# A change to a kernel

A Trainium2 kernel in raw Bass. Each change is traced through the code before it is run; then its result is given, and at the end why.

## The inputs

From the reference program:

~~~python
D_MODEL = 2048
BATCH = 1
SEQ = 256
DEPTH = 1
Q_BLOCK = 128
SWA_HEADS = 8
SWA_KV_HEADS = 2
SWA_HEAD_DIM = 64
SWA_WINDOW = 128
SB_HEADS = 4
SB_HEAD_DIM = 128
NSA_HEADS = 8
NSA_KV_HEADS = 2
NSA_HEAD_DIM = 64
CMP_BLOCK = 32
CMP_STRIDE = 16
CMP_HIDDEN = 256
SEL_BLOCK = 64
SEL_TOPK = 8
NSA_WINDOW = 512
D_FF = -(-8 * D_MODEL // (3 * 256)) * 256
NEG = -1e30
SEL_FORCE = 1e9
RMS_EPS = 1e-6
IN_SPLITS = (
    SWA_HEADS * SWA_HEAD_DIM, SWA_KV_HEADS * SWA_HEAD_DIM, SWA_KV_HEADS * SWA_HEAD_DIM,
    SB_HEADS * SB_HEAD_DIM, SB_HEADS * SB_HEAD_DIM, SB_HEADS * SB_HEAD_DIM,
    NSA_HEADS * NSA_HEAD_DIM,
    NSA_KV_HEADS * NSA_HEAD_DIM, NSA_KV_HEADS * NSA_HEAD_DIM,
    NSA_KV_HEADS * NSA_HEAD_DIM, NSA_KV_HEADS * NSA_HEAD_DIM,
    NSA_KV_HEADS * NSA_HEAD_DIM, NSA_KV_HEADS * NSA_HEAD_DIM,
    3 * NSA_HEADS,
    3 * D_MODEL,
)
N_IN = sum(IN_SPLITS)
kernel_name = "hybrid_swa_stickbreak_nsa_block"
_drawn_inputs = setup_inputs
def setup_inputs(seed: int = 0) -> dict:
    key = jax.random.key(seed)
    ks = jax.random.split(key, 20)
    f32 = jnp.float32
    def nrm(k, shape, fan_in):
        return jax.random.normal(k, shape, f32) * (fan_in ** -0.5)
    def gain(k, shape):
        return 1.0 + 0.02 * jax.random.normal(k, shape, f32)
    cmp_in = CMP_BLOCK * NSA_HEAD_DIM
    w_a = SWA_HEADS * SWA_HEAD_DIM
    w_b = SB_HEADS * SB_HEAD_DIM
    w_c = NSA_HEADS * NSA_HEAD_DIM
    return {
        "x": jax.random.normal(ks[0], (BATCH, SEQ, D_MODEL), f32),
        "norm_mix": gain(ks[1], (DEPTH, D_MODEL)),
        "w_in": nrm(ks[2], (DEPTH, D_MODEL, N_IN), D_MODEL),
        "swa_sinks": 0.5 * jax.random.normal(ks[3], (DEPTH, SWA_HEADS), f32),
        "cmp_pe_k": 0.1 * jax.random.normal(ks[4], (DEPTH, CMP_BLOCK, NSA_HEAD_DIM), f32),
        "cmp_w1_k": nrm(ks[5], (DEPTH, cmp_in, CMP_HIDDEN), cmp_in),
        "cmp_w2_k": nrm(ks[6], (DEPTH, CMP_HIDDEN, NSA_HEAD_DIM), CMP_HIDDEN),
        "cmp_pe_v": 0.1 * jax.random.normal(ks[7], (DEPTH, CMP_BLOCK, NSA_HEAD_DIM), f32),
        "cmp_w1_v": nrm(ks[8], (DEPTH, cmp_in, CMP_HIDDEN), cmp_in),
        "cmp_w2_v": nrm(ks[9], (DEPTH, CMP_HIDDEN, NSA_HEAD_DIM), CMP_HIDDEN),
        "w_branch_swa": nrm(ks[10], (DEPTH, w_a, D_MODEL), w_a),
        "w_branch_sb": nrm(ks[11], (DEPTH, w_b, D_MODEL), w_b),
        "w_branch_nsa": nrm(ks[12], (DEPTH, w_c, D_MODEL), w_c),
        "w_out": nrm(ks[13], (DEPTH, D_MODEL, D_MODEL), D_MODEL),
        "norm_ffn": gain(ks[14], (DEPTH, D_MODEL)),
        "w_gate": nrm(ks[15], (DEPTH, D_MODEL, D_FF), D_MODEL),
        "w_up": nrm(ks[16], (DEPTH, D_MODEL, D_FF), D_MODEL),
        "w_down": nrm(ks[17], (DEPTH, D_FF, D_MODEL), D_FF),
        "norm_final": gain(ks[18], (D_MODEL,)),
    }
def setup_inputs(seed=0):
    import zlib
    import numpy as np
    out = dict(_drawn_inputs(seed))
    spreads = {}
    factors = {'norm_mix': 4.566,
     'swa_sinks': 21.219,
     'cmp_pe_k': 8.0,
     'cmp_pe_v': 2.958,
     'norm_ffn': 4.038,
     'norm_final': 8.078}
    for name, (base, spread) in spreads.items():
        noise = np.random.default_rng([zlib.crc32(name.encode()), seed]).standard_normal(out[name].shape)
        drawn = base * np.exp(spread * noise) if base else spread * noise
        out[name] = jnp.asarray(drawn.astype(out[name].dtype))
    for name, factor in factors.items():
        out[name] = (out[name] * factor).astype(out[name].dtype)
    return out
~~~

## The kernel

This version passes the check below. Parts that the changes do not touch are left out, as marked.

~~~python
from contextlib import ExitStack
import concourse.bass as bass
from concourse import mybir
F32 = mybir.dt.float32
F32R = mybir.dt.float32r
ALU = mybir.AluOpType
ACT = mybir.ActivationFunctionType
AX_X = mybir.AxisListType.X
P = 128
TT = 2
S = TT * P
D = 2048
KD = D // P
W = 512
NC_D = D // W
FF = 5632
KF = FF // P
NC_F = FF // W
HD = 64
HEADS = 8
PAIRS = HEADS // 2
SB_HEADS = 4
N_CMP = 15
NP_CMP = 16
MLP_W = 256
EPS = 1e-6
NEG = -1.0e35
SCALE = 0.125
SB_SCALE = float(128) ** -0.5
QA, KA, VA = 0, 512, 640
QB, KB, VB = 768, 1280, 1792
QC, KCMP, VCMP, KSEL, VSEL, KWIN, VWIN = 2304, 2816, 2944, 3072, 3200, 3328, 3456
GC, NGC = 3584, 24
GATES = 3608
N_PROJ = GATES
WQ = 480
UK = 2
RING = 4
UPC = KD // UK
N_QKV = -(-N_PROJ // WQ)
U_MIX = N_QKV * UPC
U_OUT = U_MIX + 12 * UPC + 12 * 2
U_FFN = U_OUT + NC_D * UPC
LAG = 3
Q4 = W // 2
HALVES = ((0, 6), (6, NC_F))
KH = 4 * max(b - a for a, b in HALVES)
SEVEN = (0, 1, 2, 4, 5, 7)
GATE_SEVEN = (3, 5)
GATES_BY_SEVENS = (7, 8, 9, 10, 11)
GATE_SUMS_SLOT = 56
DOWN_SEVEN = ((1, 4, 6, 9), (2, 5, 7))
DOWN_COLS = ((1, 2, 3), (1, 2))
SIG = 6
LINE = 512
MOVING, STATIONARY = 128, 192
X_PIECES = [(0, W // 2), (W // 2, W)] + [(_c * W, (_c + 1) * W) for _c in range(1, NC_D)]
GATE_COL = [GATES + 2 * D, GATES, GATES + D]
# ... lines 59 to 71 left out
MIX = mix_plan()
CHUNKS = [("qkv", c, c * UPC, UPC) for c in range(N_QKV)]
CHUNKS += [(k, i, u, {"gate": UPC, "branch": 2}[k]) for k, i, u in MIX]
CHUNKS += [("out", c, U_OUT + c * UPC, UPC) for c in range(NC_D)]
Q_FFN = len(CHUNKS)
def ffn_plan():
    plan = []
    for h, (a, b) in enumerate(HALVES):
        for i in range(a, b):
            g, up = ([(what, i, j) for j in range(UPC)] for what in ("gate", "up"))
            plan += g[0:5] if i == a else [last[4], g[0], g[1], g[2], last[5], last[6], last[7], g[3], g[4]]
            plan += [up[0], g[5], g[6], up[1], g[7], up[2], up[3]]
            last = up
        d = [[("down", (h, c), j) for j in range(2 * (b - a))] for c in range(NC_D)]
        plan += [d[0][0], last[4], d[0][1], last[5], d[0][2], last[6], last[7]] + d[0][3:] + d[1] + d[2] + d[3]
    return plan
FFN = ffn_plan()
U_END = U_FFN + len(FFN)
AT = {entry: U_FFN + n for n, entry in enumerate(FFN)}
GATE_END = {AT["gate", i, UPC - 1]: i for i in range(NC_F)}
GATE_END_0 = AT["gate", 0, UPC - 1]
UP_END = {AT["up", i, UPC - 1]: i for i in range(NC_F)}
ACT_T_AT = {AT[("down", (h, 0), 5) if i == b - 1 else ("gate", i + 1, 5)]: i
            for h, (a, b) in enumerate(HALVES) for i in range(a, b)}
ACT_LO_AT = {v if i + 1 in (b for _, b in HALVES) else v + LAG: i for v, i in ACT_T_AT.items()}
KD_H = [2 * (b - a) for a, b in HALVES]
DOWN_END = {AT["down", (h, c), KD_H[h] - 1]: (h, c) for h in range(2) for c in range(NC_D)}
LAST_DOWN = (1, NC_D - 1)
LAST_BANK = 6
CHUNK_OF = {}
# ... lines 102 to 104 left out
def gate_by_sevens(q):
    return q < Q_FFN and CHUNKS[q][0] == "gate" and CHUNKS[q][1] in GATES_BY_SEVENS
def by_sevens(h, c):
    return c in DOWN_COLS[h]
def folded(h, c):
    return sum((g, b) <= (h, c) for g in range(2) for b in DOWN_COLS[g])
def is_seven(u):
    if U_MIX <= u < U_OUT:
        q, j = CHUNK_OF[u]
        return gate_by_sevens(q) and j in GATE_SEVEN
    if not U_FFN <= u < U_END:
        return False
    what, i, j = FFN[u - U_FFN]
    if what == "down":
        return by_sevens(*i) and j in DOWN_SEVEN[i[0]]
    return what == "up" and j in SEVEN
SEVENS = [u for u in range(U_MIX, U_END) if is_seven(u)]
N_SEVEN = {u: n for n, u in enumerate(SEVENS)}
GATE_MID = {u + GATE_SEVEN[-1]: q for q, (_, _, u, _) in enumerate(CHUNKS) if gate_by_sevens(q)}
GATE_SUM_AT = {U_MIX + GATE_SUMS_SLOT + 3 * n: n for n in range(len(GATE_SEVEN))}
DOWN_MID = {AT["down", (h, c), DOWN_SEVEN[h][-1]]: (h, c) for h in range(2) for c in DOWN_COLS[h]}
ACT_SUM_AT = {AT["down", (0, 0), 3 + 2 * n]: (0, n) for n in range(4)}
ACT_SUM_AT.update({AT["down", (1, c), j]: (1, n) for n, (c, j) in enumerate([(0, 4), (0, 7), (1, 1)])})
def act_sums(h, n):
    return h * len(DOWN_SEVEN[0]) + n
def half_of(i):
    return next(h for h, (a, b) in enumerate(HALVES) if a <= i < b)
MLP_AT = [4, 6]
MLP_PIECE = 4
N_PIECE = KD // MLP_PIECE
BRANCH_END = {i: u + 1 for k, i, u in MIX if k == "branch"}
CMP = 8
N_SOFT = 13
def soft(i):
    if i < CMP:
        return ("sel", "win")[i % 2], i // 2
    return ("cmp", None) if i == CMP else ("swa", i - CMP - 1)
def soft_slot(i):
    return 9 + 3 * i if i <= CMP else 12 + 3 * i
SOFT_AT = {soft_slot(i): i for i in range(N_SOFT)}
PROBS_T_AT = {soft_slot(i) + 5: i for i in range(N_SOFT)}
VALUES_AT = {soft_slot(i) + 6: i for i in range(N_SOFT)}
PREP = [(0, "c", KCMP, 0), (1, "c", VCMP, 1), (2, "q", QC, 0), (3, "q", QC, 1), (4, "k", KSEL, 0), (5, "k", KWIN, 1),
        (34, "q", QA, 0), (35, "q", QA, 1), (36, "k", KA, 0),
        (50, "sq", QB, 0), (51, "sq", QB, 1), (52, "sk", KB, 0), (53, "sk", KB, 1)]
PREP_AT = {p[0]: n for n, p in enumerate(PREP)}
NSA_GATES_SLOT = 3
DVE_OUT = [(NC_D - 1, 0), (0, NC_D - 1)]
ACT_OUT = [(1, 2), (1, 2)]
def stick_slot(h, step):
    return 76 + 6 * h + step
STICK = {}
# ... lines 157 to 159 left out
def merge_T_at(m):
    return BRANCH_END[2 * NC_D + m] + LAG
def out_T_at(m):
    return U_OUT + (m + 1) * UPC - 1 + LAG
def evac_engine(q):
    return "act" if CHUNKS[q][0] == "gate" and not gate_by_sevens(q) else "dve"
def gates_folded(q):
    return sum(gate_by_sevens(p) for p in range(q + 1))
def evac_count(q):
    return sum(evac_engine(r) == evac_engine(q) for r in range(q + 1))
def width(u):
    return min(WQ, N_PROJ - u // UPC * WQ) if u < U_MIX else W
def landed(u):
    units = range(u % RING, u + 1, RING)
    twice = [v for v in units if v in CHUNK_OF and CHUNKS[CHUNK_OF[v][0]][0] == "branch"
             and CHUNKS[CHUNK_OF[v][0]][1] < 2 * NC_D]
    return 16 * (len(units) + len(twice))
def slope(h):
    return 2.0 ** -(h + 1)
def head(pr, a):
    return pr + PAIRS * a
def build_layer(nc, x_in, norm_mix, w_in, sinks, pe_k, w1_k, w2_k, pe_v, w1_v, w2_v,
                w_br_a, w_br_b, w_br_c, w_out, norm_ffn, w_gate, w_up, w_down, norm_final, out):
    ctx = ExitStack()
    with ctx:
        top = [nc.sbuf_base + (MOVING - nc.sbuf_base) % LINE]
        def at(name, shape, offset, dt=F32):
            return nc.alloc_sbuf_tensor_at(name, [P] + shape, dt, offset=offset)
        def place(name, shape, dt=F32):
            n = 4
            for s in shape:
                n *= s
            n = (n + 31) // 32 * 32
            t = at(name, shape, top[0], dt)
            top[0] += n
            assert top[0] <= nc.sbuf_top, name
            return t
# ... lines 197 to 205 left out
        X = place("x", [TT, D])
        def next_line(phase):
            top[0] += (phase - top[0]) % LINE
# ... lines 209 to 245 left out
        def follow_on(name, shape, dt=F32):
            n = 4
            for d in shape:
                n *= d
            t = at(name, shape, span[0], dt)
            span[0] += n
            assert span[0] <= mid, name
            return t
# ... lines 254 to 288 left out
        def sum_buffer(u):
            return t_sum if u >= U_FFN else gate_t_sum
        def ext_buffer(u):
            e = N_SEVEN[u] % 2
            return ext_hi[:, e, :, :], gate_ext_lo[:, :, :] if u < U_FFN and e == 1 else ext_lo[:, e, :, :]
# ... lines 294 to 311 left out
        bank = [ctx.enter_context(nc.psum_tensor(f"bank{i}", [P, W], F32)) for i in range(8)]
        def sem(name):
            return ctx.enter_context(nc.semaphore(name))
# ... lines 315 to 323 left out
        ident_ready = sem("ident_ready")
        first_hT = sem("first_hT_block")
        gains_full = sem("gains_full")
        gains_ready = sem("gains_ready")
        t_full = sem("transposes_full")
        t_hi = sem("transposed_hi")
        t_lo = sem("transposed_lo")
        squares = sem("squares")
# ... lines 332 to 405 left out
        def link(eng, name, ins):
            steps[name] += 1
            ins.then_inc(step_sem[name], 1)
            eng.wait_ge(step_sem[name], steps[name])
        def blocks(w):
            return w.rearrange("(k p) n -> p k n", p=P)
# ... lines 412 to 421 left out
            def load(slot, src):
                sp.dma_start(raw[:, slot, :, :], src).then_inc(raw_ready[slot], 16)
            def free(count):
                sp.wait_ge(lo_ready, count)
# ... lines 426 to 448 left out
            def branch_in_pair_order(u, s, j, c):
                src = br_w[s][:, c:c + W].rearrange("(a k p) n -> a p k n", a=2, p=HD)[:, :, UK * j:UK * j + UK, :]
                for a in range(2):
                    sp.dma_start(raw[HD * a:HD * (a + 1), u % RING, :, :], src[a]).then_inc(raw_ready[u % RING], 16)
            def xload(n):
                cols = slice(X_PIECES[n][0], X_PIECES[n][1])
                sp.dma_start(X[:, :, cols], x_b[:, :, cols]).then_inc(x_ready[n], 16)
# ... lines 456 to 492 left out
            def select(t, pattern, base, cm, op, fill):
                return pool.affine_select(out=t, in_=t, compare_op=op, fill=fill, base=base,
                                          pattern=pattern, channel_multiplier=cm)
# ... lines 496 to 566 left out
        def _(pe):
            def transpose(dst, src, n=P):
                return pe.transpose(dst, src, ident[0:n, 0:n])
            def products(slot, lhs, pair, first, last, k0, width=W, tiles=tuple(range(TT)), halves=(0, 1), apart=False):
                l_hi, l_lo = lhs
                parts = [(h * Q4, (h + 1) * Q4) for h in halves] if width == W else [(0, width)]
                for k, t, (a, b) in [(k, t, part) for k in range(UK) for t in tiles for part in parts]:
                    moved = apart and t == TT - 1 and a > 0
                    dst = bank[LAST_BANK][:, 0:Q4] if moved else bank[2 * pair + t][:, a:b]
                    x_hi, x_lo = (m[:, k0 + k, t * P:(t + 1) * P] for m in (l_hi, l_lo))
                    w_hi, w_lo = (m[:, slot, k, a:b] for m in (whi, wlo))
                    opening = first and k == 0 and (a == 0 or moved)
                    pe.matmul(dst, x_hi, w_hi, start=opening, stop=False, skip_group_check=True)
                    pe.matmul(dst, x_hi, w_lo, start=False, stop=False, skip_group_check=True)
                    m = pe.matmul(dst, x_lo, w_hi, start=False, stop=last and k == UK - 1, skip_group_check=True)
                return m
            def unit(u, lhs, q, j, n, width=W):
                pe.wait_ge(lo_ready, u + 1)
                m = products(u % RING, lhs, q % 2, j == 0, j == n - 1, UK * j, width)
                m.then_inc(unit_used, 1)
            def pair_free(q):
                if q >= 2:
                    pe.wait_ge(emptied[evac_engine(q - 2)], evac_count(q - 2))
            opened = set()
            def into(i, b, q, lhs, rhs, stop):
                l_hi, l_lo = lhs
                r_hi, r_lo = rhs
                dst = bank[b][:, q * Q4:(q + 1) * Q4]
                pe.matmul(dst, l_hi, r_hi, start=(i, b) not in opened, stop=False, skip_group_check=True)
                opened.add((i, b))
                pe.matmul(dst, l_hi, r_lo, start=False, stop=False, skip_group_check=True)
                return pe.matmul(dst, l_lo, r_hi, start=False, stop=stop, skip_group_check=True)
            def quarters(u, k, c):
                return tuple(m[:, u % RING, k, c * Q4:(c + 1) * Q4] for m in (whi, wlo))
            def block_unit(u, key, lhs, k0, sums, two, three, stop, six=6):
                def block(k, t):
                    return tuple(m[:, k0 + k, t * P:(t + 1) * P] for m in lhs)
                if not is_seven(u):
                    for k in range(UK):
                        into(key, three, 0, block(k, 0), quarters(u, k, 0), stop)
                        into(key, two, 0, block(k, 0), quarters(u, k, 1), stop)
                        into(key, two, 1, block(k, 1), quarters(u, k, 0), stop)
                        m = into(key, three, 1, block(k, 1), quarters(u, k, 1), stop)
                    return m
                def total(r):
                    return tuple(m[:, r, :] for m in sums)
                def extra(r):
                    return tuple(m[:, r, :] for m in ext_buffer(u))
                into(key, six, 0, block(0, 0), quarters(u, 0, 0), True)
                into(key, three, 0, block(1, 0), quarters(u, 1, 0), stop)
                into(key, two, 0, total(3), quarters(u, 1, 1), stop)
                into(key, six, 1, total(1), quarters(u, 0, 1), True)
                pe.wait_ge(ext_ready, N_SEVEN[u] + 1)
                into(key, six + 1, 0, total(0), extra(0), True)
                into(key, six + 1, 1, total(2), extra(1), True)
                return into(key, two, 1, block(1, 1), extra(2), stop)
            def gate_unit(u, lhs, q, j):
                pe.wait_ge(lo_ready, u + 1)
                sums = None
                if is_seven(u):
                    n = GATE_SEVEN.index(j)
                    if gates_folded(q) == 1:
                        pe.wait_ge(hT_sum_lo, n + 1)
                    if n == 0:
                        pe.wait_ge(emptied[evac_engine(q - 1)], evac_count(q - 1))
                    sums = (hS[n][:, 0, :, :], hS[n][:, 1, :, :])
                pair, other = 2 * (q % 2), 2 * (1 - q % 2)
                block_unit(u, ("gate", q), lhs, UK * j, sums, pair, pair + 1, j == UPC - 1, six=other).then_inc(unit_used, 1)
            def straight(u):
                q, j = CHUNK_OF[u]
                kind, i, _, n = CHUNKS[q]
                if j == 0:
                    pair_free(q)
                    if gate_by_sevens(q - 1):
                        pe.wait_ge(gate_folded, gates_folded(q - 1))
                    if q == 1:
                        pe.wait_ge(squares, 2 * NC_D)
                if kind == "branch":
                    s = i // NC_D
                    pe.wait_ge(values_read, (CMP + 1, N_SOFT, N_SOFT + SB_HEADS)[s])
                    lhs = (yT_hi[:, s % 2, :, :], yT_lo[:, s % 2, :, :])
                elif kind == "out":
                    lhs = (hT_hi, hT_lo)
                    if i == 0:
                        pe.wait_ge(t_lo, UPC + j + 1)
                else:
                    lhs = (hT_hi, hT_lo)
                    if q == 0:
                        pe.wait_ge(t_lo, j + 1)
                if gate_by_sevens(q):
                    gate_unit(u, lhs, q, j)
                    return
                unit(u, lhs, q, j, n, min(WQ, N_PROJ - i * WQ) if kind == "qkv" else W)
            def transposes_of_rows(n, b, src):
                for k in range(UK):
                    for t in range(TT):
                        m = transpose(bank[b][:, k * S + t * P:k * S + (t + 1) * P], src[:, t, k * P:(k + 1) * P])
                m.then_inc(t_full, 1)
            def values(i, h, v):
                dst = bank[7][HD * h:HD * (h + 1), :]
                pe.matmul(dst[:, S:2 * S], v[0], pT[:, i % 2, h, 0:S], start=True, stop=False)
                return pe.matmul(dst[:, S + P:2 * S], v[1], pT[:, i % 2, h, S:3 * P], start=False, stop=True)
            def mixer_step(k):
                if k in PREP_AT:
                    p = PREP_AT[k]
                    _, what, col, b = PREP[p]
                    if p in (0, 5):
                        pe.wait_ge(emptied["dve"], -(-(col + P) // WQ))
                    if p >= 2:
                        pe.wait_ge(prep_done, p - 1)
                    if p == 6:
                        pe.wait_ge(scores_sb, CMP + 1)
                    if p == 9:
                        pe.wait_ge(scores_sb, N_SOFT)
                    dst = bank[4 + b]
                    if what == "q":
                        if b == 0:
                            pe.wait_ge(q_rows_ready, 1 if col == QC else 2)
                        for a in range(2):
                            for t in range(TT):
                                m = transpose(dst[:, a * S + t * P:a * S + (t + 1) * P],
                                              q_rows[:, t, 2 * b + a, :, :].rearrange("p a d -> p (a d)"))
                    elif what in ("sq", "sk"):
                        for a in range(2):
                            for t in range(TT):
                                c = col + P * (2 * b + a)
                                m = transpose(dst[:, a * S + t * P:a * S + (t + 1) * P], proj[:, t, c:c + P])
                    elif what == "k":
                        for t in range(TT):
                            m = transpose(dst[:, t * P:(t + 1) * P], proj[:, t, col:col + P])
                    else:
                        for g in range(2):
                            for t in range(TT):
                                for a in range(2):
                                    c = (g * S + t * P) // 2
                                    m = pe.matmul(dst[HD * a:HD * (a + 1), c:c + P // 2],
                                                  proj[:, t, col + HD * g:col + HD * (g + 1)], ident[:, a:P:2],
                                                  start=True, stop=True)
                    m.then_inc(prep_full, 1)
                for n, at_slot in enumerate(MLP_AT):
                    if k == at_slot:
                        pe.wait_ge(prep_done, 2)
                        pe.wait_ge(w1_ready[n], 16 * N_PIECE)
                        for r in range(N_PIECE):
                            for c in range(4):
                                kb = 4 * r + c
                                m = pe.matmul(bank[6 + n][32 * c:32 * (c + 1), 0:MLP_W], blkT[:, kb, n, :],
                                              w1[n][:, kb, :], start=r == 0, stop=r == N_PIECE - 1)
                        m.then_inc(sums_full, 1)
                    if k == at_slot + 2:
                        pe.wait_ge(sums_read, n + 1)
                        pe.wait_ge(fold_ready, 1)
                        for a in range(2):
                            m = pe.matmul(bank[6 + n][:, 2 * NP_CMP * a:2 * NP_CMP * (a + 1)],
                                          hid[:, a * P:(a + 1) * P], fold[:, :], start=True, stop=True)
                        m.then_inc(hidT_full, 1)
                    if k == at_slot + 4:
                        pe.wait_ge(w2_ready, 48)
                        pe.wait_ge(hidT_ready, n + 1)
                        for a in range(2):
                            if n == 0:
                                m = pe.matmul(bank[6][:, 256:288], w2k[:, a, :, :].rearrange("p r d -> p (r d)"),
                                              hid_k[:, a, :, :].rearrange("p g n -> p (g n)"),
                                              start=a == 0, stop=a == 1)
                            else:
                                m = pe.matmul(bank[7][:, 256:256 + HD], hid_v[:, a, :, :, :].rearrange("p r g n -> p (r g n)"),
                                              w2v[:, a, :], start=a == 0, stop=a == 1)
                        m.then_inc(mlp_down, 1)
                if k in SOFT_AT:
                    i = SOFT_AT[k]
# ... lines 737 to 786 left out
                for h, s in STICK.get(k, []):
                    if s == 0:
                        pe.wait_ge(prep_done, len(PREP))
                        if h >= 2:
                            pe.wait_ge(z_ready, h - 1)
                        dst = bank[4 + h % 2]
                        pe.matmul(dst[:, 0:S], skT[:, h, 0:P], sqT[:, h, :], start=True, stop=True)
                        pe.matmul(dst[:, S:3 * P], skT[:, h, P:S], sqT[:, h, P:S], start=True,
                                  stop=True).then_inc(z_full, 1)
                    if s == 5:
# ... lines 797 to 830 left out
            def act_transposes(i):
                if i >= 1:
                    pe.wait_ge(aT_lo, 2 * i)
                for t in range(TT):
                    pe.wait_ge(act_full, i * TT + t + 1)
                    for g in range(2):
                        for k in range(UK):
                            m = transpose(bank[4 + g][:, k * S + t * P:k * S + (t + 1) * P],
                                          act_rows[:, t, (2 * g + k) * P:(2 * g + k + 1) * P])
                        if t == TT - 1:
                            m.then_inc(aT_full, 1)
            def up_unit(u, i, j):
                sums = None
                if is_seven(u):
                    n = SEVEN.index(j)
                    if i == 0:
                        pe.wait_ge(h_sum_lo, n + 1)
                    sums = (h2S_hi[:, n, :, :], h2S_lo[:, n, :, :])
                return block_unit(u, ("up", i), (h2T_hi, h2T_lo), UK * j, sums, 2, 3, j == UPC - 1)
# ... lines 850 to 868 left out
                        pe.wait_ge(silu_ready, i)
                    if i == 0:
                        pe.wait_ge(t_lo, 2 * UPC + j + 1)
                    pe.wait_ge(lo_ready, u + 1)
                    products(u % RING, (h2T_hi, h2T_lo), 0, j == 0, j == UPC - 1, UK * j).then_inc(unit_used, 1)
                elif what == "up":
                    if j == 0 and i == 0:
                        pair_free(Q_FFN + 1)
                        pe.wait_ge(squares, 2 * TT * NC_D)
                    elif j == 0:
                        pe.wait_ge(up_emptied, i)
                        if half_of(i) != half_of(i - 1):
                            pe.wait_ge(added, TT * NC_D)
                    pe.wait_ge(lo_ready, u + 1)
                    up_unit(u, i, j).then_inc(unit_used, 1)
                else:
                    h, c = i
                    n, done = KD_H[h], TT * (NC_D * h + c - 1)
                    if j == 0 and c == 0:
                        pe.wait_ge(silu_ready, HALVES[h][1])
                    elif j == 0 and c == 1:
                        pe.wait_ge(up_emptied, HALVES[h][1])
                    elif j == 0:
                        pe.wait_ge(added, done)
                    if i == LAST_DOWN and j == 0:
                        pe.wait_ge(down_folded, folded(h, c))
                    if c == 0:
                        pe.wait_ge(aT_lo, 2 * (HALVES[h][0] + j // 2 + 1))
                    if i == LAST_DOWN and j >= n - RING:
                        return
                    pe.wait_ge(lo_ready, u + 1)
                    if by_sevens(h, c):
                        down_unit(u, h, c, j).then_inc(unit_used, 1)
                        return
                    products(u % RING, (actT_hi, actT_lo), c % 2, j == 0, j == n - 1, UK * j,
                             apart=i == LAST_DOWN).then_inc(unit_used, 1)
            def last_units():
                n = KD_H[1]
                def finishing(t, halves):
                    for j in range(n - RING, n):
                        u = AT["down", LAST_DOWN, j]
                        if t == 0:
                            pe.wait_ge(lo_ready, u + 1)
                        m = products(u % RING, (actT_hi, actT_lo), LAST_DOWN[1] % 2, False, j == n - 1, UK * j,
                                     tiles=(t,), halves=halves, apart=True)
                        if t == TT - 1 and 1 in halves:
                            m.then_inc(unit_used, 1)
                    return m
                finishing(0, (0, 1)).then_inc(tile0_full, 1)
                finishing(1, (0,)).then_inc(tile1_half_full, 1)
                finishing(1, (1,))
            pe.wait_ge(ident_ready, 1)
            def warm_up(n):
                for _ in range(n):
                    transpose(bank[7][:, 0:P], ident[:, :])
            warm_up(14)
            def x_transposes(m):
                pe.wait_ge(x_ready[m if m < 2 else m // 2 + 1], 16)
                if m >= 4:
                    pe.wait_ge(t_lo, m - 3)
                transposes_of_rows(m, 4 + m % 4, X[:, :, 2 * m * P:(2 * m + 2) * P])
            def first_pass(x_part, w_part, opening):
                for k in range(UK):
                    if opening and k == 1:
                        pe.wait_ge(t_hi, 1)
                    for t in range(TT):
                        m = pe.matmul(bank[t][:, 0:WQ], x_part[:, k, t * P:(t + 1) * P], w_part[:, 0, k, 0:WQ],
                                      start=opening and k == 0, stop=False, skip_group_check=True)
                return m
            x_transposes(0)
            warm_up(2)
            pe.wait_ge(norm_row_ready, 16)
            transpose(bank[2][:, 0:KD], rows[0:KD, 0, :], KD).then_inc(gains_full, 1)
            warm_up(10)
            for u in range(UPC):
                if u == 0:
                    pe.wait_ge(first_hT, 1)
                    pe.wait_ge(first_hi_ready, 1)
                    first_pass(hT_hi, whi, True)
                    x_transposes(1)
                    pe.wait_ge(t_lo, 1)
                    first_pass(hT_lo, whi, False)
                    x_transposes(2)
                    pe.wait_ge(lo_ready, 1)
                    first_pass(hT_hi, wlo, False).then_inc(unit_used, 1)
                else:
                    straight(u)
                for m in range(u + 3, min(u + 4, UPC)):
                    x_transposes(m)
                if u == 3:
                    pe.wait_ge(rows_ready, 48)
                    pe.wait_ge(gains_ready, 1)
                    for a in range(1, 4):
                        m = transpose(bank[2][:, KD * a:KD * (a + 1)], rows[0:KD, a, :], KD)
                    m.then_inc(gains_full, 1)
            with pe.Fori(0, (N_QKV - 2) // 2) as i:
                for c in range(2):
                    q0 = 1 + c
                    if c == 0:
                        pe.wait_ge(squares, 2 * NC_D)
                    for j in range(UPC):
                        u0 = UPC * q0 + j
                        pe.wait_ge(lo_ready, i * (2 * UPC) + (u0 + 1))
                        products(u0 % RING, (hT_hi, hT_lo), q0 % 2, j == 0, j == UPC - 1,
                                 UK * j, WQ).then_inc(unit_used, 1)
            for u in range(U_MIX - UPC, U_FFN):
                straight(u)
                follow(u)
            for u in range(U_FFN, U_END):
                ffn_unit(u)
                if u <= out_T_at(NC_D - 1):
                    follow(u)
                if u in ACT_T_AT:
                    act_transposes(ACT_T_AT[u])
            last_units()
        @block.scalar
        def _(act):
            def split(u):
                s = u % RING
                if u >= RING:
                    act.wait_ge(unit_used, u - RING + 1)
                if is_seven(u):
                    act.wait_ge(w_summed, N_SEVEN[u] + 1)
                else:
                    act.wait_ge(raw_ready[s], landed(u))
                act.activation(whi[:, s, :, 0:width(u)], raw[:, s, :, 0:width(u)], ACT.Copy)\
                   .then_inc(hi_ready, 2 if u == 1 else 1)
                if is_seven(u):
                    n = N_SEVEN[u]
                    if n >= 2:
                        act.wait_ge(unit_used, SEVENS[n - 2] + 1)
                    act.activation(ext_buffer(u)[0], sum_buffer(u)[:, :, :], ACT.Copy).then_inc(ext_hi_ready, 1)
            def split_in_loop(u0, rounds, units, cols=W):
                s = u0 % RING
                act.wait_ge(raw_ready[s], rounds * 16 + landed(u0))
                act.wait_ge(unit_used, units + (u0 - RING + 1))
                act.activation(whi[:, s, :, 0:cols], raw[:, s, :, 0:cols], ACT.Copy).then_inc(hi_ready, 1)
            def hi_of_transposed(n, b, dst, gain):
                act.wait_ge(t_full, n + 1)
                src = bank[b][:, :].rearrange("p (k s) -> p k s", k=UK)
                if gain is None:
                    act.activation(dst, src, ACT.Copy).then_inc(t_hi, 1)
                else:
                    for k in range(UK):
                        last = act.activation(dst[:, k, :], src[:, k, :], ACT.Copy, scale=gain[:, k:k + 1])
                        if n == 0 and k == 0:
                            last.then_inc(first_hT, 1)
                    last.then_inc(t_hi, 1)
            def square(t, c, junk, done):
                if done:
                    act.wait_ge(squares, done)
                act.activation(junk[:, :], X[:, t, c * W:(c + 1) * W], ACT.Square,
                               accum_out=sumsq[:, t, c:c + 1]).then_inc(squares, 1)
            def root(n, tiles=slice(0, TT)):
                act.wait_ge(mean_ready, n)
                act.activation(stat[:, 1, tiles], stat[:, 0, tiles], ACT.Sqrt).then_inc(root_ready, 1)
            def gate_silu(v, i):
                act.wait_ge(unit_used, v + 1)
                if i == 0:
                    act.wait_ge(rstd_ready, 2)
                else:
                    act.wait_ge(act_full, i * TT)
                for t in range(TT):
                    last = act.activation(silu[:, t, :], bank[t][:, :], ACT.Silu, scale=rstd[:, t:t + 1])
                last.then_inc(silu_ready, 1)
            def copy_products(v, i):
                act.wait_ge(unit_used, v + 1)
                if i >= 1:
                    act.wait_ge(up_emptied, i)
                if i == HALVES[1][0]:
                    act.wait_ge(down_folded, len(DOWN_COLS[0]))
                act.activation(p_sb[:, :, :].rearrange("p q c -> p (q c)"), bank[6][:, :], ACT.Copy).then_inc(p_copied, 1)
            def copy_gate_products(v, q):
                i = CHUNKS[q][1]
                act.wait_ge(unit_used, v + 1)
                act.wait_ge(emptied["dve"], evac_count(branch_q[i - SIG]))
                quarter = sig[:, i % SIG, :, :].rearrange("p t (c n) -> p (t c) n", c=2)
                act.activation(quarter[:, 0:4:3, :], bank[2 * (1 - q % 2)][:, :].rearrange("p (q c) -> p q c", q=2),
                               ACT.Copy).then_inc(gate_copied, 1)
            def copy_down_products(v, h, c):
                act.wait_ge(unit_used, v + 1)
                if c == DOWN_COLS[h][0]:
                    act.wait_ge(a_sum_lo, act_sums(h, len(DOWN_SEVEN[h])))
                else:
                    act.wait_ge(down_folded, folded(h, c) - 1)
                act.activation(p_sb[:, :, :].rearrange("p q c -> p (q c)"), bank[6][:, :], ACT.Copy)\
                   .then_inc(down_copied, 1)
            def hi_of_act_sums(h, n):
                act.wait_ge(a_summed, act_sums(h, n) + 1)
                act.activation(aS[n][:, 0, :, :], a_sum[:, :, :], ACT.Copy).then_inc(a_sum_hi, 1)
            def hi_of_act(i):
                for g in range(2):
                    act.wait_ge(aT_full, 2 * i + g + 1)
                    b0 = 4 * (i - HALVES[half_of(i)][0]) + 2 * g
                    act.activation(actT_hi[:, b0:b0 + 2, :], bank[4 + g][:, :].rearrange("p (k s) -> p k s", k=UK),
                                   ACT.Copy).then_inc(aT_hi, 1)
            def copy_blocks(m, g):
                k0 = 4 * m + 2 * g
                act.wait_ge(t_full, 2 * UPC + 2 * m + g + 1)
                act.wait_ge(h_sum_hi, sum(j < 2 * m + g - 1 for j in SEVEN))
                act.activation(h_sb[:, g, 0, :], bank[4 + g][:, 0:P], ACT.Copy, scale=gainT[:, 1, k0:k0 + 1])
                act.activation(h_sb[:, g, 1, :], bank[4 + g][:, S + P:2 * S], ACT.Copy,
                               scale=gainT[:, 1, k0 + 1:k0 + 2]).then_inc(h_copied, 1)
            def hi_of_sums(n, g):
                act.wait_ge(h_summed, n + 1)
                act.activation(h2S_hi[:, n, :, :], h_sum[:, g, :, :], ACT.Copy).then_inc(h_sum_hi, 1)
            def follow(v):
                q, j = CHUNK_OF.get(v, (0, 0))
                kind, i, _, n = CHUNKS[q]
                if v in GATE_MID:
                    copy_gate_products(v, GATE_MID[v])
                if v - 1 in GATE_SUM_AT:
                    m = GATE_SUM_AT[v - 1]
                    act.wait_ge(hT_summed, m + 1)
                    act.activation(hS[m][:, 0, :, :], h_total[m][:, :, :], ACT.Copy).then_inc(hT_sum_hi, 1)
                if v - 2 in CHUNK_OF:
                    p, jp = CHUNK_OF[v - 2]
                    if gate_by_sevens(p) and jp == UPC - 1:
# ... lines 1087 to 1194 left out
            def gains(n, a):
                act.wait_ge(gains_full, n)
                src = bank[2][:, KD * a.start:KD * a.stop].rearrange("p (a k) -> p a k", k=KD)
                act.activation(gainT[:, a, :], src, ACT.Copy).then_inc(gains_ready, 1)
                act.wait_ge(gains_ready, n)
# ... lines 1200 to 1227 left out
            def scale_piece(t, n):
                act.wait_ge(gained, n + 1)
                piece = X[:, t, n * W:(n + 1) * W]
                act.activation(piece, piece, ACT.Copy, scale=rstd[:, t:t + 1]).then_inc(scaled["act"], 1)
# ... lines 1232 to 1250 left out
        def _(dve):
            def chain(ins):
                link(dve, "dve", ins)
            def split_unit(slot, count, cols=W):
                dve.wait_ge(hi_ready, count)
                lo, w, hi = (m[:, slot, :, 0:cols] for m in (wlo, raw, whi))
                dve.tensor_tensor(lo, w, hi.bitcast(F32), ALU.subtract).then_inc(lo_ready, 1)
# ... lines 1258 to 1290 left out
            def lo_of_sums(n, g):
                dve.wait_ge(h_sum_hi, n + 1)
                dve.tensor_tensor(h2S_lo[:, n, :, :], h_sum[:, g, :, :], h2S_hi[:, n, :, :].bitcast(F32),
                                  ALU.subtract).then_inc(h_sum_lo, 1)
# ... lines 1295 to 1311 left out
            def sums_of_hT(n):
                k0 = UK * GATE_SEVEN[n]
                chain(dve.tensor_tensor(h_both[:, :, :], hT_hi[:, k0:k0 + 2, :].bitcast(F32),
                                        hT_lo[:, k0:k0 + 2, :].bitcast(F32), ALU.add))
                (h11, h12), (h21, h22) = ((h_both[:, k, 0:P], h_both[:, k, P:S]) for k in range(UK))
                s1, s2, s3, s4 = (h_total[n][:, r, :] for r in range(4))
                dve.tensor_tensor(s3, h12, h11, ALU.subtract)
                chain(dve.tensor_tensor(s1, h12, h22, ALU.add))
                chain(dve.tensor_tensor(s2, s1, h11, ALU.subtract))
                dve.tensor_tensor(s4, h21, s2, ALU.subtract).then_inc(hT_summed, 1)
            def lo_of_hT_sums(n):
                dve.wait_ge(hT_sum_hi, n + 1)
                dve.tensor_tensor(hS[n][:, 1, :, :], h_total[n][:, :, :], hS[n][:, 0, :, :].bitcast(F32),
                                  ALU.subtract).then_inc(hT_sum_lo, 1)
            def gate_quarters(q):
                return sig[:, CHUNKS[q][1] % SIG, :, :].rearrange("p t (c n) -> p (t c) n", c=2)
            def fold_gate(v, q):
                seven = bank[2 * (1 - q % 2) + 1][:, :].rearrange("p (q c) -> p q c", q=2)
                quarter = gate_quarters(q)
                dve.wait_ge(unit_used, v + 1)
                dve.wait_ge(gate_copied, gates_folded(q))
                chain(dve.tensor_tensor(gate_u_two[:, :], quarter[:, 0, :], quarter[:, 3, :], ALU.add))
                chain(dve.tensor_tensor(quarter[:, 1:3, :], seven, gate_u_two[:, :].unsqueeze(1).to_broadcast([P, 2, Q4]),
                                        ALU.add))
                dve.tensor_tensor(quarter[:, 3, :], seven[:, 0, :], quarter[:, 2, :], ALU.add).then_inc(gate_folded, 1)
            def finish_gate(v, q):
                quarter = gate_quarters(q)
                two, three = (bank[2 * (q % 2) + b][:, :].rearrange("p (q c) -> p q c", q=2) for b in range(2))
                dve.wait_ge(unit_used, v + 1)
                dve.wait_ge(gate_folded, gates_folded(q))
                dve.tensor_tensor(quarter[:, 1:3, :], two, quarter[:, 1:3, :], ALU.add)
                dve.tensor_tensor(quarter[:, 0:4:3, :], three, quarter[:, 0:4:3, :], ALU.add).then_inc(emptied["dve"], 1)
# ... lines 1344 to 1353 left out
                chain(dve.tensor_tensor(s1, a12, a22, ALU.add))
                chain(dve.tensor_tensor(s2, s1, a11, ALU.subtract))
                dve.tensor_tensor(s4, a21, s2, ALU.subtract).then_inc(a_summed, 1)
            def lo_of_act_sums(h, n):
                dve.wait_ge(a_sum_hi, act_sums(h, n) + 1)
                dve.tensor_tensor(aS[n][:, 1, :, :], a_sum[:, :, :], aS[n][:, 0, :, :].bitcast(F32),
                                  ALU.subtract).then_inc(a_sum_lo, 1)
            def quarter_pairs(c):
                blocks = X[:, :, :].rearrange("p t d -> p (t d)").rearrange("p (b n) -> p b n", n=Q4)
                q = 2 * NC_D
                return blocks[:, 2 * c + 1:2 * c + q + 1:q - 1, :], blocks[:, 2 * c:2 * c + q + 2:q + 1, :]
            def fold_down(v, h, c):
                seven = bank[7][:, :].rearrange("p (q c) -> p q c", q=2)
                inner, outer = quarter_pairs(c)
                dve.wait_ge(unit_used, v + 1)
                dve.wait_ge(down_copied, folded(h, c))
                chain(dve.tensor_tensor(u_two[:, :], p_sb[:, 0, :], p_sb[:, 1, :], ALU.add))
                chain(dve.tensor_tensor(u_four[:, :, :], seven, u_two[:, :].unsqueeze(1).to_broadcast([P, 2, Q4]), ALU.add))
                chain(dve.tensor_tensor(p_sb[:, 1, :], seven[:, 0, :], u_four[:, 1, :], ALU.add))
                dve.tensor_tensor(inner, inner, u_four[:, :, :], ALU.add)
                dve.tensor_tensor(outer, outer, p_sb[:, :, :], ALU.add).then_inc(down_folded, 1)
            def lo_of_act(i):
                for g in range(2):
                    dve.wait_ge(aT_hi, 2 * i + g + 1)
                    b0 = 4 * (i - HALVES[half_of(i)][0]) + 2 * g
                    dve.tensor_tensor(actT_lo[:, b0:b0 + 2, :], bank[4 + g][:, :].rearrange("p (k s) -> p k s", k=UK),
                                      actT_hi[:, b0:b0 + 2, :].bitcast(F32), ALU.subtract).then_inc(aT_lo, 1)
            def add_down(v, h, c):
                cols = slice(c * W, (c + 1) * W)
                if (h, c) == LAST_DOWN:
                    dve.wait_ge(tile0_full, 1)
                    dve.tensor_tensor(X[:, 0, cols], bank[2 * (c % 2)][:, :], X[:, 0, cols], ALU.add).then_inc(added, 1)
                    norm(3, 3 * TT * NC_D - TT + 1, slice(0, 1))
                    scale_out(0)
                    for half, src in enumerate((bank[2 * (c % 2) + 1], bank[LAST_BANK])):
                        if half == 0:
                            dve.wait_ge(tile1_half_full, 1)
                        else:
                            dve.wait_ge(unit_used, v + 1)
                        piece = X[:, 1, c * W + half * Q4:c * W + (half + 1) * Q4]
                        dve.tensor_tensor(piece, src[:, 0:Q4], piece, ALU.add).then_inc(added, 1)
                    dve.wait_ge(squares, 3 * TT * NC_D)
                    chain(dve.tensor_reduce(out=stat[:, 2, 1:2], in_=sumsq[:, 1, :], axis=AX_X, op=ALU.add))
                    chain(dve.tensor_scalar(stat[:, 3, 1:2], stat[:, 2, 1:2], 1.0 / D, EPS, ALU.mult, ALU.add))
                    dve.wait_ge(squares, 3 * TT * NC_D + 1)
                    dve.scalar_tensor_tensor(stat[:, 0, 1:2], sumsq_end[:, :], 1.0 / D, stat[:, 3, 1:2],
                                             ALU.mult, ALU.add).then_inc(mean_ready, 1)
                    inverse_root(4, slice(1, 2))
                    scale_out(1)
                    return
                if by_sevens(h, c):
                    dve.wait_ge(unit_used, v + 1)
                    dve.wait_ge(down_folded, folded(h, c))
                    for b, quarter in zip((2 * (c % 2), 2 * (c % 2) + 1), quarter_pairs(c)):
                        dve.tensor_tensor(quarter, bank[b][:, :].rearrange("p (q c) -> p q c", q=2), quarter,
                                          ALU.add).then_inc(added, 1)
                    return
                for t in range(TT):
                    dve.wait_ge(unit_used, v + 1)
                    dve.tensor_tensor(X[:, t, cols], bank[2 * (c % 2) + t][:, :], X[:, t, cols], ALU.add).then_inc(added, 1)
            def scale_out(t):
                dve.wait_ge(rstd_ready, 3 + t)
                dve.wait_ge(gfin_ready, 16)
                for n in DVE_OUT[t]:
                    piece = X[:, t, n * W:(n + 1) * W]
                    if n == NC_D - 1:
                        last = dve.scalar_tensor_tensor(piece, piece, rstd[:, t:t + 1], gfin[:, D - W:D],
                                                        ALU.mult, ALU.mult)
                    else:
                        dve.wait_ge(gained, n + 1)
                        last = dve.tensor_scalar(piece, piece, rstd[:, t:t + 1], None, ALU.mult)
                    last.then_inc(scaled["dve"], 1)
            def lo_of_transposed(n, b, lo, hi, gain):
                dve.wait_ge(t_hi, n + 1)
                src = bank[b][:, :].rearrange("p (k s) -> p k s", k=UK)
                if gain is None:
                    dve.tensor_tensor(lo, src, hi.bitcast(F32), ALU.subtract).then_inc(t_lo, 1)
                else:
                    for k in range(UK):
                        last = dve.scalar_tensor_tensor(lo[:, k, :], src[:, k, :], gain[:, k:k + 1],
                                                        hi[:, k, :].bitcast(F32), ALU.mult, ALU.subtract)
                    last.then_inc(t_lo, 1)
            def norm(n, done, tiles=slice(0, TT)):
                dve.wait_ge(squares, done)
                total, mean = (stat[:, r, tiles] for r in (2, 0))
                chain(dve.tensor_reduce(out=total, in_=sumsq[:, tiles, :], axis=AX_X, op=ALU.add))
                dve.tensor_scalar(mean, total, 1.0 / D, EPS, ALU.mult, ALU.add).then_inc(mean_ready, 1)
                inverse_root(n, tiles)
            def inverse_root(n, tiles):
                root, y, z = (stat[:, r, tiles] for r in (1, 3, 4))
                dve.wait_ge(root_ready, n)
                chain(dve.reciprocal(y, root))
                for t in range(tiles.start, tiles.stop):
                    y_t = stat[:, 3, t:t + 1]
                    last = dve.scalar_tensor_tensor(stat[:, 4, t:t + 1], y_t, stat[:, 0, t:t + 1], y_t, ALU.mult, ALU.mult)
                chain(last)
                chain(dve.tensor_scalar(z, z, -0.5, 1.5, ALU.mult, ALU.add))
                dve.tensor_tensor(rstd[:, tiles], y, z, ALU.mult).then_inc(rstd_ready, 1)
            def split_y(r, k, src):
                chain(dve.tensor_copy(yT_hi[:, r, k, :], src))
                return dve.tensor_tensor(yT_lo[:, r, k, :], src, yT_hi[:, r, k, :].bitcast(F32), ALU.subtract)
            def empty_projection(pair, cols, w=WQ):
                for t in range(TT):
                    last = dve.tensor_scalar(proj[:, t, cols], bank[2 * pair + t][:, 0:w], rstd[:, t:t + 1], None, ALU.mult)
                last.then_inc(emptied["dve"], 1)
            def follow(v):
                q, j = CHUNK_OF.get(v, (0, 0))
                kind, i, _, n = CHUNKS[q]
                pair = q % 2
                if j == n - 1 and kind == "qkv":
                    dve.wait_ge(unit_used, v + 1)
                    empty_projection(pair, slice(i * WQ, min((i + 1) * WQ, N_PROJ)), width(v))
                if v in GATE_SUM_AT:
                    sums_of_hT(GATE_SUM_AT[v])
                if v - 1 in GATE_SUM_AT:
                    lo_of_hT_sums(GATE_SUM_AT[v - 1])
                if v in GATE_MID:
                    fold_gate(v, GATE_MID[v])
                if j == n - 1 and gate_by_sevens(q):
                    finish_gate(v, q)
                if j == n - 1 and kind == "branch":
                    s, c = i // NC_D, i % NC_D
                    dve.wait_ge(unit_used, v + 1)
                    dve.wait_ge(emptied["act"], i + 1)
                    cols = slice(c * W, (c + 1) * W)
                    for t in range(TT):
                        dst = merged[:, t, cols] if s == 0 else sig[:, i % SIG, t, :]
                        last = dve.tensor_tensor(dst, bank[2 * pair + t][:, :], sig[:, i % SIG, t, :], ALU.mult)
                    if s > 0:
                        chain(last)
                        last = dve.tensor_tensor(merged[:, :, cols], merged[:, :, cols], sig[:, i % SIG, :, :], ALU.add)
                    last.then_inc(emptied["dve"], 1)
                if j == n - 1 and kind == "out":
                    dve.wait_ge(unit_used, v + 1)
                    dve.wait_ge(x_again[i], 16)
                    for t in range(TT):
                        last = dve.tensor_tensor(X[:, t, i * W:(i + 1) * W], bank[2 * pair + t][:, :],
                                                 X[:, t, i * W:(i + 1) * W], ALU.add)
                    last.then_inc(emptied["dve"], 1)
                if v in UP_END:
                    up_rows(v, UP_END[v])
                if v in ACT_LO_AT:
                    lo_of_act(ACT_LO_AT[v])
                if v in ACT_SUM_AT:
                    sums_of_act(*ACT_SUM_AT[v])
                if v - 1 in ACT_SUM_AT:
                    lo_of_act_sums(*ACT_SUM_AT[v - 1])
                if v in DOWN_MID:
                    fold_down(v, *DOWN_MID[v])
                if v in DOWN_END:
                    add_down(v, *DOWN_END[v])
                mixer_step(v - U_MIX)
                for m in range(NC_D):
# ... lines 1507 to 1541 left out
            def quadrant_sum():
                dve.wait_ge(ident_ready, 1)
                dve.tensor_reduce(out=fold[:, :], in_=ident[:, :].rearrange("p (q c) -> p c q", q=4), axis=AX_X,
                                  op=ALU.add).then_inc(fold_ready, 1)
# ... lines 1546 to 1706 left out
_OUT = (1, S, D)
def kernel(x, norm_mix, w_in, swa_sinks, cmp_pe_k, cmp_w1_k, cmp_w2_k, cmp_pe_v, cmp_w1_v, cmp_w2_v,
# ... lines 1709 to 1721 left out
    for name, a in arrays.items():
        ap = nc.dram_tensor(name, a.shape, mybir.dt.from_np(a.dtype), kind="ExternalInput").ap()
        args.append(ap if name == "in_norm_final" else ap[0])
    res = nc.dram_tensor("out", _OUT, F32, kind="ExternalOutput").ap()
# ... lines 1726 to 1729 left out
~~~

## The check

Each version is built for the chip and then run in the instruction-level simulator with its race detector on. The run must end, and the outputs must be finite and agree with the reference within bounds. A version can fail by a data race, a semaphore race, a deadlock, NaN or inf, wrong values, a read of memory that it has not written, or a refusal by the build. The simulator fills memory that was never written with NaN and refuses most reads of bytes that still belong to an earlier tile.

## Change 1, to the kernel above

~~~diff
--- before.py
+++ after.py
@@ -939,7 +939,7 @@
             warm_up(2)
             pe.wait_ge(norm_row_ready, 16)
             transpose(bank[2][:, 0:KD], rows[0:KD, 0, :], KD).then_inc(gains_full, 1)
-            warm_up(10)
+            warm_up(6)
             for u in range(UPC):
                 if u == 0:
                     pe.wait_ge(first_hT, 1)
@@ -1424,12 +1424,14 @@
                         last = dve.tensor_scalar(piece, piece, rstd[:, t:t + 1], None, ALU.mult)
                     last.then_inc(scaled["dve"], 1)
             def lo_of_transposed(n, b, lo, hi, gain):
-                dve.wait_ge(t_hi, n + 1)
+                dve.wait_ge(first_hT, 1) if n == 0 else dve.wait_ge(t_hi, n + 1)
                 src = bank[b][:, :].rearrange("p (k s) -> p k s", k=UK)
                 if gain is None:
                     dve.tensor_tensor(lo, src, hi.bitcast(F32), ALU.subtract).then_inc(t_lo, 1)
                 else:
                     for k in range(UK):
+                        if n == 0 and k == 1:
+                            dve.wait_ge(t_hi, 1)
                         last = dve.scalar_tensor_tensor(lo[:, k, :], src[:, k, :], gain[:, k:k + 1],
                                                         hi[:, k, :].bitcast(F32), ALU.mult, ALU.subtract)
                     last.then_inc(t_lo, 1)
~~~

### Trace

1. The diff, in order.
   - `warm_up(10)` becomes `warm_up(6)`: four fewer PE transposes into `bank[7][:, 0:P]`, with no semaphore.
   - The opening wait of `lo_of_transposed` becomes `first_hT >= 1` when n == 0. For other n it stays `t_hi >= n + 1`.
   - In the gain branch, n == 0 and k == 1 gets a new `dve.wait_ge(t_hi, 1)`. It touches `bank[4]`, `hT_hi`, `hT_lo` and `gainT`; no allocation changes.

2. Warm-up. Does any count or datum depend on those transposes? `warm_up` has no `then_inc`, and bank 7 columns 0:128 receive throwaway values. The next printed PE write of bank 7 here is `x_transposes(3)` (4 + 3 % 4 = 7), on the same queue. The Trainium skill states that PE matmuls start and complete in program order, so six writes precede it just as ten did. Only time changes.

3. Who increments `first_hT`? In `hi_of_transposed`, `if n == 0 and k == 0: last.then_inc(first_hT, 1)`, in the gain branch. PE already waits `first_hT >= 1` before its first pass, so the passing kernel does deliver it. One increment, value 0 to 1: no second increment printed could meet the wait. DVE and PE both only wait on it.

4. First trip, n = 0, k = 0. DVE reads `src[:, 0, :]`, bank 4 columns 0:256, then `gain[:, 0:1]` and `hi[:, 0, :]`, and writes `lo[:, 0, :]`.
   - `hi[:, 0, :]` is written by the very ACT instruction that carries the increment.
   - Bank 4 was filled under `t_full >= 1`, and `x_transposes` puts that increment on the last of its four transposes. ACT waited for it before k = 0, so DVE inherits that order.
   - `gainT` is written in `gains`, after which ACT waits `gains_ready >= n`. ACT's k = 0 itself uses the gain, so its completion follows the gain's arrival.

5. k = 1. DVE waits `t_hi >= 1`, which ACT attaches to its second instruction (`last.then_inc(t_hi, 1)` after the loop). Then it reads columns 256:512 and `hi[:, 1, :]`, both settled, and increments `t_lo` to 1. Middle trip n = 3 still waits `t_hi >= 4`; n = 7 waits 8. A `gain is None` call would skip the inner wait, but at n = 0 the gain form must run or PE would never see `first_hT`.

6. Could the shorter wait create a cycle? ACT k = 1 needs nothing from DVE: in that function there is no wait between k = 0 and k = 1. DVE at k = 1 waits for ACT only, so it advances. PE waits `t_lo >= 1` after `x_transposes(1)`, and that arrives later in the same way. No cycle.

7. Overwrite of bank 4. `x_transposes(4)` writes it after `t_lo >= 1`. `t_lo` comes from the k = 1 instruction. VectorE's queue is strict FIFO and k = 1 follows k = 0, so both reads have ended. The intervening transposes go to banks 5, 6 and 7.

8. ACT k = 1 beside DVE k = 0. ACT reads bank 4 columns 256:512 and writes `hi[:, 1, :]`; DVE reads columns 0:256 and `hi[:, 0, :]`, and writes `lo[:, 0, :]`. No bytes are written by one and touched by the other, so there is no byte race. But both read bank 4 on all partitions with nothing ordering them. The Trainium skill's PSUM page says two engines on one bank and quadrant collide, reads against reads included, and readers mostly get wrong data on silicon. Formerly `t_hi >= 1` kept the two apart. This is a real new hazard on the chip.

9. Does the check report it? The printed passing code offers a hint. `copy_blocks` has ACT read `bank[4 + g]` after only `t_full` and `h_sum_hi`, without `t_lo`, while `lo_of_transposed` reads its bank under `t_hi`. Its callers, and `sums_of_h2`, are left out, so that overlap is likely but not proved. The check's stated subject is unordered accesses; two reads leave no order-dependent value there. This stays open.

10. Legality. The operands of `scalar_tensor_tensor` are unchanged: one PSUM tensor, a pointer scalar, one SBUF tensor, output to SBUF. The conditional expression issues exactly one wait either way.

11. Weighing. Values, counts and progress close. The riskiest new access is DVE's read of bank 4 at k = 0 beside ACT's read of the other half; `first_hT` covers its data and the k = 1 wait covers the rest. Forecast: a pass is somewhat likelier, with a reported bank conflict the main alternative.

Verdict before the run: it passes the check (chance of passing: 62 in 100).

### Result

The version failed with a data race.

~~~text
PsumBankConflict: PSUM bank conflict (core 0): DVE READ(bank4) and the earlier Activation READ(bank4) both use PSUM bank 4, partitions 0-31, and nothing orders them: the earlier instruction is Activation instruction #5 and engine DVE is only synchronized with Activation instructions through #4.
Prior Instruction I-12827 : ACT Activation out=[dt.float32r@hT_hi_59_set+256:[[4096, 128], [1, 256]]] in=[dt.float32@bank4_set+256:[[512, 128], [1, 256]], 0, dt.float32@gains_T_53_set+1:[[64, 128], [1, 1]], 0] func=ActivationFunctionType.Copy  update:S[transposed_hi]++1
Current Instruction I-14964 : DVE TensorScalarPtr wait:S[first_hT_block]>=1 out=[dt.float32r@hT_lo_60_set:[[4096, 128], [1, 256]]] in=[dt.float32@bank4_set:[[512, 128], [1, 256]], dt.float32@gains_T_53_set:[[64, 128], [1, 1]], dt.float32@hT_hi_59_set:[[4096, 128], [1, 256]]] op0=AluOpType.mult reverse0=False op1=AluOpType.subtract reverse1=False apply_transpose=False is_tensor_scalar_addr=False is_scalar_tensor_tensor=True is_tensor_tensor_scan=False negate_second_output=False 
~~~

## Trying a fix

Step 8 found this: DVE's k = 0 read of `bank4`, released by `first_hT_block` at Activation #4, is unordered with ACT #5's read at +256. A repair must give the second block another bank; bank 6 stays unused by PE until `t_lo >= 1`.

~~~diff
--- before.py
+++ after.py
@@ -658,8 +658,9 @@
                     return
                 unit(u, lhs, q, j, n, min(WQ, N_PROJ - i * WQ) if kind == "qkv" else W)
-            def transposes_of_rows(n, b, src):
+            def transposes_of_rows(n, b, src, second=None):
                 for k in range(UK):
                     for t in range(TT):
-                        m = transpose(bank[b][:, k * S + t * P:k * S + (t + 1) * P], src[:, t, k * P:(k + 1) * P])
+                        dst = bank[b if k == 0 or second is None else second]
+                        m = transpose(dst[:, k * S + t * P:k * S + (t + 1) * P], src[:, t, k * P:(k + 1) * P])
                 m.then_inc(t_full, 1)
             def values(i, h, v):
@@ -927,5 +928,5 @@
                 if m >= 4:
                     pe.wait_ge(t_lo, m - 3)
-                transposes_of_rows(m, 4 + m % 4, X[:, :, 2 * m * P:(2 * m + 2) * P])
+                transposes_of_rows(m, 4 + m % 4, X[:, :, 2 * m * P:(2 * m + 2) * P], 6 if m == 0 else None)
             def first_pass(x_part, w_part, opening):
                 for k in range(UK):
@@ -1011,5 +1012,6 @@
                 else:
                     for k in range(UK):
-                        last = act.activation(dst[:, k, :], src[:, k, :], ACT.Copy, scale=gain[:, k:k + 1])
+                        part = bank[6][:, S:2 * S] if n == 0 and k == 1 else src[:, k, :]
+                        last = act.activation(dst[:, k, :], part, ACT.Copy, scale=gain[:, k:k + 1])
                         if n == 0 and k == 0:
                             last.then_inc(first_hT, 1)
@@ -1433,5 +1435,6 @@
                         if n == 0 and k == 1:
                             dve.wait_ge(t_hi, 1)
-                        last = dve.scalar_tensor_tensor(lo[:, k, :], src[:, k, :], gain[:, k:k + 1],
+                        part = bank[6][:, S:2 * S] if n == 0 and k == 1 else src[:, k, :]
+                        last = dve.scalar_tensor_tensor(lo[:, k, :], part, gain[:, k:k + 1],
                                                         hi[:, k, :].bitcast(F32), ALU.mult, ALU.subtract)
                     last.then_inc(t_lo, 1)
~~~

ACT k = 1 reads bank 6 while DVE k = 0 reads bank 4; DVE k = 1 still waits for `t_hi`. `x_transposes(2)` overwrites bank 6 only after PE's `t_lo >= 1`, which covers both reads. No count changes, and `t_full` stays on the last transpose. The remaining risk is a left-out early user of bank 6 or a left-out reader of the first block; neither is likely, so a pass is expected. Chance of passing: 88 in 100.

The patched version passed the check.

The run confirms that the conflict is gone and that nothing else in the check fails, though the patched version was not run on a chip. The patch cures the fault: it separates the banks and adds no wait, so DVE's early start and the six warm-up transposes both stay. The forecast's "neither is likely" about users of bank 6 or readers of the first block guessed at left-out lines. No run tested a hunk alone. Another bank was not the only possible repair, as the try's "must" has it: keeping the wait for `t_hi >= 1` ahead of DVE's k = 0 read also orders the two reads, but it takes back the early start.

## Why change 1 failed

The deciding rule stands in the Trainium skill on PSUM: two engines on one bank and quadrant conflict, reads against reads included, even at disjoint columns. Before the change, `t_hi >= 1`, attached to ACT's k = 1 instruction, ended both ACT reads before DVE's first. A chip would be exposed to harm where the reads overlap: the skill reports a collision error and mostly wrong data for colliding readers.

The trace in hindsight. Step 8 found the exact pair and called it "a real new hazard on the chip". Step 9 then went wrong: "two reads leave no order-dependent value there". That assumed the checker follows bytes only. The printed check says only that a data race fails a version, not that two reads of one bank are exempt, and the skill's rule needs no shared byte, so the conflict of step 8 was the likelier outcome before the run.

Step 9 also leaned on `copy_blocks`, whose callers are not printed. An overlap there was called likely without proof. Its wait `t_full >= 2 * UPC + 2 * m + g + 1` shows that the transposes have ended, and its wait on `h_sum_hi` concerns sums of earlier blocks. Neither shows whether DVE may be reading the same bank then, so it was no evidence that such conflicts go unreported.

Step 11 named the right access, then claimed that `first_hT` "covers its data and the k = 1 wait covers the rest". The k = 1 wait comes after DVE's k = 0 read, so it cannot order that read against ACT's k = 1. Step 7 holds and helped the patched version: PE's wait for `t_lo >= 1` also precedes `x_transposes(2)`, which overwrites bank 6.

To carry over. When the wait before a PSUM access is moved to an earlier increment, list what the other engines may still do on that bank, beginning with the next instructions of the engine that increments. Accesses by two engines to one bank and quadrant need an order, reads against reads included, even at disjoint columns.
